# A change to a kernel

A Trainium2 kernel in Tile. Each change is traced through the code before it is run; then its result is given, and at the end why.

## The inputs

From the reference program:

~~~python
D_MODEL = 1024
BATCH = 1
SEQ = 2048
DEPTH = 2
N_EVEN = (DEPTH + 1) // 2
N_ODD = DEPTH // 2
NSA_HEADS = 8
NSA_KV_HEADS = 2
NSA_GROUP = NSA_HEADS // NSA_KV_HEADS
NSA_HEAD_DIM = 64
NSA_WIDTH = NSA_HEADS * NSA_HEAD_DIM
NSA_KV_WIDTH = NSA_KV_HEADS * NSA_HEAD_DIM
CMP_BLOCK = 32
CMP_STRIDE = 16
SLC_BLOCK = 64
SLC_TOPK = 8
WINDOW = 512
Q_BLOCK = 128
FORCE_BONUS = 1e4
NEG_INF = -1e30
SGU_GROUPS = 8
SGU_GROUP_DIM = 64
SGU_WIDTH = SGU_GROUPS * SGU_GROUP_DIM
SGU_CHUNK = 128
CONV_WIDTH = D_MODEL
CONV_KERNEL = 31
RMS_EPS = 1e-6
LN_EPS = 1e-5
EVEN_SPLIT_SIZES = (NSA_WIDTH, NSA_KV_WIDTH, NSA_KV_WIDTH, NSA_KV_WIDTH, NSA_KV_WIDTH,
                    NSA_KV_WIDTH, NSA_KV_WIDTH, 3 * NSA_HEADS, NSA_WIDTH,
                    SGU_WIDTH, SGU_WIDTH, SGU_WIDTH)
EVEN_IN_WIDTH = sum(EVEN_SPLIT_SIZES)
EVEN_MIX_WIDTH = NSA_WIDTH + SGU_WIDTH
kernel_name = "nsa_sgu_conformer_hybrid"
_first_inputs = setup_inputs
_narrow_inputs = setup_inputs
~~~

The reference program's inputs, by name, type and shape:

~~~text
x: float32 [1, 2048, 1024]
norm_pre: float32 [2, 1024]
norm_post: float32 [2, 1024]
even_w_in: float32 [1, 1024, 3352]
even_cmp_k_pe: float32 [1, 32, 64]
even_cmp_k_w1: float32 [1, 2048, 64]
even_cmp_k_w2: float32 [1, 64, 64]
even_cmp_v_pe: float32 [1, 32, 64]
even_cmp_v_w1: float32 [1, 2048, 64]
even_cmp_v_w2: float32 [1, 64, 64]
even_sgu_ln_g: float32 [1, 512]
even_sgu_ln_b: float32 [1, 512]
even_sgu_w: float32 [1, 8, 128, 128]
even_sgu_b: float32 [1, 8, 128]
even_w_out: float32 [1, 1024, 1024]
odd_w_in: float32 [1, 1024, 3072]
odd_dw_w: float32 [1, 31, 1024]
odd_dw_b: float32 [1, 1024]
odd_ln_g: float32 [1, 1024]
odd_ln_b: float32 [1, 1024]
odd_w_out: float32 [1, 1024, 1024]
~~~

## The kernel

This version passes the check below. Parts that the changes do not touch are left out, as marked.

~~~python
from contextlib import ExitStack
import concourse.bass as bass
import concourse.tile as tile
from concourse import mybir
from concourse.masks import make_identity
from concourse._compat import with_exitstack
F32 = mybir.dt.float32
F32R = mybir.dt.float32r
I32 = mybir.dt.int32
BF16 = mybir.dt.bfloat16
AF = mybir.ActivationFunctionType
ALU = mybir.AluOpType
AX = mybir.AxisListType
PSUM = bass.MemoryType.PSUM
DRAM = bass.MemoryType.DRAM
P = 128
S = 2048
D = 1024
KT = D // P
NT = S // P
HALF = 1024
NEG = -1e30
LOWEST = -3e38
PICKED = 1e30
TAPS = 31
RMS_EPS = 1e-6
LN_EPS = 1e-5
C_Q, C_KC, C_VC, C_KS, C_VS, C_KW, C_VW, C_G, C_ZA, C_U, C_V, C_ZB = (
    0, 512, 640, 768, 896, 1024, 1152, 1280, 1304, 1816, 2328, 2840)
def merge(a, na, b, nb):
    ia = ib = 0
    while a is not None or b is not None:
        if b is None or (a is not None and ia * nb <= ib * na):
            if next(a, merge) is merge:
                a = None
            ia += 1
        else:
            if next(b, merge) is merge:
                b = None
            ib += 1
class Trunk:
    def __init__(self, ctx, tc, args):
        self.tc, self.nc, self.a, self.ctx = tc, tc.nc, args, ctx
        self.n = 0
        self.turns = 0
    def name(self, s):
        self.n += 1
        return f"{s}_{self.n}"
    def pool(self, ctx, name, bufs=1, space=None):
        kw = {} if space is None else {"space": space}
        return ctx.enter_context(self.tc.tile_pool(name=name, bufs=bufs, **kw))
    def tile(self, pool, shape, dt, tag, bufs=None):
        kw = {} if bufs is None else {"bufs": bufs}
        return pool.tile(shape, dt, name=self.name(tag), tag=tag, **kw)
    def split(self, hi, lo, src, hi_eng, lo_eng):
        if hi_eng is self.nc.scalar:
            self.nc.scalar.copy(hi, src)
        else:
            hi_eng.tensor_copy(hi, src)
        lo_eng.tensor_tensor(lo, src, hi.bitcast(F32), ALU.subtract)
    def rstd(self, pool, out, mean_sq, eps):
        v = self.nc.vector
        shape = list(out.shape)
        x = self.tile(pool, shape, F32, "rs_x", 2)
        i = self.tile(pool, shape, I32, "rs_i", 2)
        t = self.tile(pool, shape, F32, "rs_t", 2)
        v.tensor_scalar(x, mean_sq, eps, None, ALU.add)
        v.tensor_scalar(i, x.bitcast(I32), 1, None, ALU.logical_shift_right)
        v.tensor_scalar(out.bitcast(I32), i, -1, 0x5F3759DF, ALU.mult, ALU.add)
        v.tensor_scalar(x, x, -0.5, None, ALU.mult)
        for _ in range(3):
            v.tensor_tensor(t, out, out, ALU.mult)
            v.tensor_tensor(t, t, x, ALU.mult)
            v.scalar_tensor_tensor(out, t, 1.5, out, ALU.add, ALU.mult)
    def load_w(self, pool, pieces):
        nc = self.nc
        n = sum(p.shape[1] for p in pieces)
        raw = self.tile(pool, [P, KT, n], F32, "wraw", 1)
# ... lines 79 to 83 left out
        hi = self.tile(pool, [P, KT, n], F32R, "whi")
        lo = self.tile(pool, [P, KT, n], F32R, "wlo")
        self.split(hi, lo, raw, nc.scalar, nc.gpsimd)
        return hi, lo
    def dense_T(self, w, c0, hs):
# ... lines 89 to 91 left out
        for hhi, hlo in hs:
            o = self.tile(self.ps, [P, 512], F32, "A")
            for k in range(KT):
                wk = slice(c0, c0 + P)
                nc.tensor.matmul(o, whi[:, k, wk], hhi[:, k], start=(k == 0), stop=False)
                nc.tensor.matmul(o, whi[:, k, wk], hlo[:, k], start=False, stop=False)
                nc.tensor.matmul(o, wlo[:, k, wk], hhi[:, k], start=False, stop=(k == KT - 1))
            outs.append(o)
        return outs
    def dense_N(self, out, h, t0, w, c0, n):
        nc = self.nc
        whi, wlo = w
        hhi, hlo = h
        for k in range(KT):
            nc.tensor.matmul(out, hhi[:, k, t0:t0 + P], whi[:, k, c0:c0 + n],
                             start=(k == 0), stop=False)
            nc.tensor.matmul(out, hhi[:, k, t0:t0 + P], wlo[:, k, c0:c0 + n],
                             start=False, stop=False)
            nc.tensor.matmul(out, hlo[:, k, t0:t0 + P], whi[:, k, c0:c0 + n],
                             start=False, stop=(k == KT - 1))
    def load_rows(self, pool, rows, tags=None, tag="xin", bufs=4):
        xs = []
        for j, r in enumerate(rows):
            if tags is None:
                x = self.tile(pool, [P, D], F32, tag, bufs)
            else:
                if j % 2 == 0:
                    pair = self.tile(pool, [P, 2, D], F32, tags[j // 2])
                x = pair[:, j % 2]
            self.nc.sync.dma_start(x, r)
            xs.append(x)
        return xs
    def normed_T(self, pool, xs, g, bufs, tags=("hhi", "hlo")):
        nc = self.nc
        hhi = self.tile(pool, [P, KT, 512], F32R, tags[0], bufs)
        hlo = self.tile(pool, [P, KT, 512], F32R, tags[1], bufs)
        ss = self.tile(pool, [P, 4], F32, "nss", 2)
        rs = self.tile(pool, [P, 4], F32, "nrs", 2)
        for j, x in enumerate(xs):
            junk = self.tile(pool, [P, D], BF16, "junk")
            nc.scalar.activation(junk, x, AF.Square, scale=1.0 / 32, accum_out=ss[:, j:j + 1])
        self.rstd(pool, rs, ss, RMS_EPS)
        for j, x in enumerate(xs):
            nc.vector.tensor_scalar(x, x, rs[:, j:j + 1], None, ALU.mult)
        for k in range(KT):
            pt = self.tile(self.ps, [P, 512], F32, "T", 2)
            for j in range(4):
                nc.tensor.transpose(pt[:, P * j:P * j + P], xs[j][:, P * k:P * k + P], self.ident)
            nc.scalar.activation(hhi[:, k], pt, AF.Copy, scale=g[:, k:k + 1])
            nc.vector.scalar_tensor_tensor(hlo[:, k], pt, g[:, k:k + 1], hhi[:, k].bitcast(F32),
                                           ALU.mult, ALU.subtract)
        return hhi, hlo
    def setup(self):
        nc, a = self.nc, self.a
        c = self.c = self.pool(self.ctx, "const")
        dr = self.dr = self.pool(self.ctx, "spill", 1, DRAM)
        self.q_d = dr.tile([2, 512, S], F32, name="q_d", tag="q_d")
        self.ksw_d = dr.tile([2, 256, S], F32, name="ksw_d", tag="ksw_d")
        self.vsw_d = dr.tile([S, 4, P], F32, name="vsw_d", tag="vsw_d")
        self.kvc_d = dr.tile([256, S], F32, name="kvc_d", tag="kvc_d")
        self.za_d = dr.tile([512, S], F32, name="za_d", tag="za_d")
        self.ab_d = dr.tile([D, S], F32, name="ab_d", tag="ab_d")
        self.x1_d = dr.tile([S, D], F32, name="x1_d", tag="x1_d")
        self.y_d = dr.tile([D, 8, 256], F32, name="y_d", tag="y_d")
        self.yc_d = dr.tile([D, 8, 256], F32, name="yc_d", tag="yc_d")
        self.z_d = dr.tile([D, 8, 256], F32, name="z_d", tag="z_d")
        self.dwr_d = dr.tile([D, 47], F32, name="dwr_d", tag="dwr_d")
        self.same = c.tile([P, 16], F32, name="same", tag="same")
        self.ident = c.tile([P, P], F32, name="ident", tag="ident")
        make_identity(nc, self.ident)
        nc.vector.tensor_reduce(self.same, self.ident.rearrange("q (j c) -> q c j", c=16), AX.X, ALU.add)
        self.gpre = c.tile([P, 2, KT], F32, name="gpre", tag="gpre")
    def load_gpre(self):
        for l in range(2):
            self.nc.sync.dma_start(self.gpre[:, l], self.a["norm_pre"][l].rearrange("(k p) -> p k", p=P))
    def setup_sgu(self, pool):
        nc, a = self.nc, self.a
        wn = self.tile(pool, [P, D], F32, "xin", 4).rearrange("p (g j) -> p g j", g=8)
# ... lines 170 to 172 left out
        self.sw_hi = pool.tile([P, 8, P], F32R, name="sw_hi", tag="sw_hi")
        self.sw_lo = pool.tile([P, 8, P], F32R, name="sw_lo", tag="sw_lo")
        for q in range(2):
            pt = self.tile(self.ps, [P, 512], F32, "T", 2)
# ... lines 177 to 180 left out
        self.sb = pool.tile([P, 8], F32, name="sb", tag="sb")
        nc.sync.dma_start(self.sb, a["even_sgu_b"][0].rearrange("g i -> i g"))
        self.sg = pool.tile([P, 2, 512], F32, name="sg", tag="sg")
# ... lines 184 to 186 left out
    def project(self, half):
        nc, a = self.nc, self.a
        W = a["even_w_in"][0]
# ... lines 190 to 192 left out
        rows = lambda s: [a["x"][0, r:r + P, :] for r in range(s, s + 512, P)]
# ... lines 194 to 201 left out
        def plain_T(w, c0, dst):
            for c, o in enumerate(self.dense_T(w, c0, hs)):
                st = self.tile(hp, [P, 512], F32, "stage", 4)
                nc.scalar.copy(st, o)
                nc.sync.dma_start(dst[:, t0 + 512 * c:t0 + 512 * c + 512], st)
        def split_T(w, c0, dst, f, scale):
            for c, o in enumerate(self.dense_T(w, c0, hs)):
                hi = self.tile(hp, [P, 512], F32R, "sthi", 2)
                lo = self.tile(hp, [P, 512], F32R, "stlo", 2)
                s = slice(t0 + 512 * c, t0 + 512 * c + 512)
                nc.scalar.mul(hi, o, scale)
                nc.vector.scalar_tensor_tensor(lo, o, scale, hi.bitcast(F32), ALU.mult, ALU.subtract)
                nc.sync.dma_start(dst[0, f:f + P, s], hi.bitcast(F32))
                nc.sync.dma_start(dst[1, f:f + P, s], lo.bitcast(F32))
        gvs = [self.tile(hp, [P, 4, 512], F32, "gv", 2) for _ in range(2)]
        wv.append(self.load_w(self.wp, [col(C_V + 256, 256)]))
        for i, w in enumerate(wv):
            for t in range(8):
                o = self.tile(self.ps, [P, 512], F32, "A")
# ... lines 221 to 227 left out
        for c in range(2):
            vhi = self.tile(hp, [P, 4, 512], F32R, "vhi")
            vlo = self.tile(hp, [P, 4, 512], F32R, "vlo")
            mv = self.tile(hp, [P, 4, 2], F32, "bmv", 2)
            rs = self.tile(hp, [P, 4], F32, "brs", 2)
            for t in range(4):
                st = self.tile(hp, [P, 6], F32, "bst", 2)
# ... lines 235 to 248 left out
            for g in range(8):
                o = self.tile(self.ps, [P, 512], F32, "A")
# ... lines 251 to 257 left out
        for t in range(8):
            o = self.tile(self.ps, [P, 512], F32, "A")
            self.dense_N(o[:, :280], hs[t // 4], P * (t % 4), w, 0, 280)
            kt = half * 8 + t
            st = self.tile(hp, [P, 4, P], F32R, "vstage", 2)
# ... lines 263 to 274 left out
        for i in range(4):
# ... lines 276 to 279 left out
            for c, o in enumerate(self.dense_T(wu, P * (i % 2), hs)):
                st = self.tile(hp, [P, 512], F32, "stage", 4)
                nc.scalar.activation(st, o, AF.Gelu_apprx_tanh)
                gu.append(st)
            for c, o in enumerate(self.dense_T(wz, P * (i % 2), hs)):
                st = gu[c]
                th = self.tile(hp, [P, 512], F32, "th", 2)
# ... lines 287 to 289 left out
                pt = self.tile(self.ps, [P, 512], F32, "T", 2)
# ... lines 291 to 296 left out
        for i in range(2):
            w = self.load_w(self.wp, [col(C_ZA + 256 * i, 256)])
            for j in range(2):
                f = 256 * i + P * j
                for c, o in enumerate(self.dense_T(w, P * j, hs)):
                    st = self.tile(hp, [P, 512], F32, "stage", 4)
                    th = self.tile(hp, [P, 512], F32, "th", 2)
# ... lines 304 to 307 left out
    def compress(self, pool):
# ... lines 309 to 312 left out
        w1s = self.tile(pool, [P, 2, 8, P], F32, "vlo")
        nc.gpsimd.memset(w1s, 0.0)
        for ty, nm in enumerate(("k", "v")):
            w2 = self.tile(pool, [P, P], F32, "w2")
            nc.gpsimd.memset(w2, 0.0)
            pe = self.tile(pool, [P, 32], F32, "pe")
# ... lines 319 to 322 left out
            o = self.tile(self.ps, [P, 512], F32, "A")
            src = self.tile(pool, [P, S], F32, "vhi")
            nc.sync.dma_start(src, self.kvc_d[P * ty:P * ty + P, :])
            w1d = a[f"even_cmp_{nm}_w1"][0].rearrange("(l d) e -> d l e", d=64)
            for l in range(32):
# ... lines 328 to 332 left out
                blk = self.tile(pool, [P, P], F32, "blk", 3)
                nc.vector.tensor_scalar(blk[:, :nb], src[:, l:l + 16 * nb - 15:16], pe[:, l:l + 1], None, ALU.add)
                nc.tensor.matmul(o[:, :nb], w1[:, l % 8], blk[:, :nb], start=(l == 0), stop=(l == 31))
            hs = self.tile(pool, [P, P], F32, "hs")
            th = self.tile(pool, [P, P], F32, "cth")
# ... lines 338 to 340 left out
            o2 = self.tile(self.ps, [P, 512], F32, "A")
# ... lines 342 to 354 left out
    def attention_consts(self, c):
        nc = self.nc
        self.winm = c.tile([P, 640], F32, name="winm", tag="winm")
# ... lines 358 to 362 left out
        self.cmpm = c.tile([P, 248], F32, name="cmpm", tag="cmpm")
# ... lines 364 to 367 left out
        self.rowok = c.tile([P, 1], F32, name="rowok", tag="rowok")
# ... lines 369 to 371 left out
        self.bonus = c.tile([P, NT, 32], F32, name="bonus", tag="bonus")
# ... lines 373 to 381 left out
    def load_q(self, qt):
        nc, ap = self.nc, self.ap_
        hi = self.tile(ap, [P, 8, P], F32R, "qhi", 3)
        lo = self.tile(ap, [P, 4, P], F32R, "qlo", 3)
        src = self.q_d[:, :, P * qt:P * qt + P].rearrange("y (h d) t -> y d h t", d=64)
        for g in range(2):
            r = slice(64 * g, 64 * g + 64)
            nc.sync.dma_start(hi[r].bitcast(F32), src[0])
            nc.sync.dma_start(lo[r].bitcast(F32), src[1, :, 4 * g:4 * g + 4])
        return hi, lo
    def load_kv(self, c):
        nc = self.nc
        s = slice(512 * c, 512 * c + 512)
        src = self.ksw_d[:, :, s].rearrange("x (y g d) t -> x g d y t", g=2, d=64)
        for g in range(2):
            r, q = slice(64 * g, 64 * g + 64), slice(64 - 64 * g, 128 - 64 * g)
            nc.sync.dma_start(self.K[r, :, g, s].bitcast(F32), src[0, g])
            nc.sync.dma_start(self.K[q, :, g, s].bitcast(F32), src[1, g])
        nc.sync.dma_start(self.V[:, 4 * c:4 * c + 4].bitcast(F32),
                          self.vsw_d[s].rearrange("(k p) y d -> p k y d", p=P))
    def scores(self, out, q, g, r, K, ks):
        nc = self.nc
        hi, lo = q
        rows = slice(64 * g, 64 * g + 64)
        nc.tensor.matmul(out, hi[:, 4 * g + r, :], K[:, g, ks], start=True, stop=False)
        nc.tensor.matmul(out, lo[rows, r, :], K[rows, g, ks], start=False, stop=True)
    def ttr(self, out, in0, mask, acc):
        self.nc.vector.tensor_tensor_reduce(out=out, in0=in0, in1=mask, scale=1.0, scalar=LOWEST,
                                            op0=ALU.add, op1=ALU.max, accum_out=acc)
    def stage_c(self, qt, g, q):
        nc, ap = self.nc, self.ap_
        Pc = self.tile(ap, [P, 4, P], F32, "Pc", 4)
        mx = self.tile(ap, [P, 4], F32, "cmx", 2)
        sm = self.tile(ap, [P, 4], F32, "csm", 2)
        o = self.tile(self.ps, [P, 4, P], F32, "A", 3)
# ... lines 417 to 429 left out
        if qt >= 4:
            pad = self.tile(ap, [P, 132], F32, "pad", 2)
            tmp = self.tile(ap, [P, P], F32, "ctmp", 2)
            imp = self.tile(ap, [P, 32], F32, "imp", 2)
            half = self.tile(ap, [P, 33], F32, "half", 2)
            top = self.tile(ap, [P, 8], F32, "top", 2)
            bm = self.tile(ap, [P, 32], F32, "bm", 4)
# ... lines 437 to 456 left out
    def stage_s(self, qt, g, pair, q, bm, out):
        nc, ap = self.nc, self.ap_
        mx = self.tile(ap, [P, 2, 2, 5], F32, "smx", 3)
        sm = self.tile(ap, [P, 2, 2], F32, "ssm", 3)
        nm = self.tile(ap, [P, 2, 2], F32, "nm", 3)
# ... lines 462 to 465 left out
        Ps = [self.tile(ap, [P, S], F32, "Ps", 4) for _ in range(2)]
        Pw = [self.tile(ap, [P, 640], F32, "Pw", 4) for _ in range(2)]
        out.append((Ps, Pw))
        for r in range(2):
# ... lines 470 to 472 left out
            for i, s in enumerate(range(w0, end, step)):
                o = self.tile(self.ps, [P, 512], F32, "A", 3)
# ... lines 475 to 480 left out
            for s in range(0, end, 512):
                e = min(s + 512, end)
                o = self.tile(self.ps, [P, 512], F32, "A", 3)
# ... lines 484 to 510 left out
    def stage_v(self, qt, g, pair, Pc, Ps, Pw):
        nc, ap = self.nc, self.ap_
        w0 = max(0, qt - 4)
        items = [([Pc[:, 2 * pair + r] for r in range(2)], self.Vc[:, g])]
        for k in range(w0, qt + 1):
            items.append(([Pw[r][:, P * (k - w0):P * (k - w0) + P] for r in range(2)], self.V[:, k, 2 + g]))
        for k in range(qt + 1):
            items.append(([Ps[r][:, P * k:P * k + P] for r in range(2)], self.V[:, k, g]))
        O = self.tile(self.ps, [P, 256], F32, "O", 1)
        def turn(i):
            two = items[i:i + 2]
            n = 256 * len(two)
            pt = self.tile(self.ps, [P, 512], F32, "T", 4)
            for j, (ps, _) in enumerate(two):
                for r in range(2):
                    c = 256 * j + P * r
                    nc.tensor.transpose(pt[:, c:c + P], ps[r], self.ident)
            hi = self.tile(ap, [P, 512], F32R, "pth", 5)
            lo = self.tile(ap, [P, 512], F32R, "ptl", 5)
            self.turns += 1
            if self.turns % 5:
                self.split(hi[:, :n], lo[:, :n], pt[:, :n], nc.scalar, nc.vector)
            else:
                raw = self.tile(ap, [P, 512], F32, "ptr", 2)
                nc.scalar.copy(raw[:, :n], pt[:, :n])
                nc.scalar.copy(hi[:, :n], pt[:, :n])
                nc.gpsimd.tensor_tensor(lo[:, :n], raw[:, :n], hi[:, :n].bitcast(F32), ALU.subtract)
            return hi, lo
        LAG = 6
        ready = {}
        for i in range(0, len(items) + LAG, 2):
            if i < len(items):
                ready[i] = turn(i)
            i -= LAG
            if i >= 0:
                hi, lo = ready.pop(i)
                for j, (_, v) in enumerate(items[i:i + 2]):
                    c = slice(256 * j, 256 * j + 256)
                    nc.tensor.matmul(O, v, hi[:, c], start=(i + j == 0), stop=False)
                    nc.tensor.matmul(O, v, lo[:, c], start=False, stop=(i + j == len(items) - 1))
            yield
        f = 256 * g + P * pair
        hd = lambda t: t.rearrange("(h d) t -> d h t", d=64)
        t = self.tile(ap, [64, 256], F32, "osum", 2)
        nc.scalar.copy(t, O[64:128, :])
        nc.vector.tensor_tensor(t, O[0:64, :], t, ALU.add)
        nc.sync.dma_start(hd(self.ab_d[f:f + P, P * qt:P * qt + P]), t.rearrange("d (h t) -> d h t", t=P))
        yield
    def attention(self):
        order = [*range(NT)]
        units = [(qt, g, p) for qt in order for g in range(2) for p in range(2)]
        q, c, loaded = {}, {}, [0]
        def front(i):
            if i >= len(units):
                return
            qt, g, p = units[i]
            if p == 0:
                if g == 0:
                    while loaded[0] <= qt // 4:
                        self.load_kv(loaded[0])
                        loaded[0] += 1
                    q[qt] = self.load_q(qt)
                c[qt, g] = self.stage_c(qt, g, q[qt])
        front(0)
        front(2)
        prev = None
        for i, (qt, g, p) in enumerate(units):
            if p == 0:
                front(i + 4)
            out = []
            n_s = 2 * (1 + (2 if qt >= 4 else 1) + (qt + 4) // 4)
            s = self.stage_s(qt, g, p, q[qt], c[qt, g][1], out)
            if prev is None:
                for _ in s:
                    pass
            else:
                pq = prev[0]
                n_v = (1 + pq + 1 + min(pq, 4) + 1 + 1) // 2 + 3
                merge(s, n_s, self.stage_v(*prev), n_v)
            prev = (qt, g, p, c[qt, g][0], *out[0])
        for _ in self.stage_v(*prev):
            pass
    def wout_pieces(self, W, raws, places):
        nc = self.nc
        w = {}
        for i in range(4):
            n, h = divmod(i, 2)
            raw = self.tile(*raws[i][:1], [P, 4, 512], F32, raws[i][1])
            nc.sync.dma_start(raw, W[512 * h:512 * h + 512, 512 * n:512 * n + 512]
                              .rearrange("(k p) n -> p k n", p=P))
            w[n, h] = [self.tile(pool, [P, 4, 512], F32R, tag) for pool, tag in places[i]]
            self.split(*w[n, h], raw, nc.scalar, nc.gpsimd)
        return w
    def out_project(self, lhs, w, gpost, scale, resid, write):
        nc, pool = self.nc, self.lp
        x = self.tile(pool, [P, D], F32, "x", 5)
        nc.sync.dma_start(x, resid)
        ss = self.tile(pool, [P, 2], F32, "oss", 2)
        rs = self.tile(pool, [P, 1], F32, "ors", 2)
        junk = self.tile(pool, [P, D], BF16, "junk")
        t = self.tile(pool, [P, D], F32, "yn")
        hhi, hlo = lhs
        ys = []
        for n in range(2):
            y = self.tile(self.ps, [P, 512], F32, "A")
            for k in range(KT):
                wh, wl = (part[:, k % 4] for part in w[n, k // 4])
                nc.tensor.matmul(y, hhi[:, k], wh, start=(k == 0), stop=False)
                nc.tensor.matmul(y, hhi[:, k], wl, start=False, stop=False)
                nc.tensor.matmul(y, hlo[:, k], wh, start=False, stop=(k == KT - 1))
            nc.scalar.activation(junk[:, 512 * n:512 * n + 512], y, AF.Square, scale=scale / 32,
                                 accum_out=ss[:, n:n + 1])
            ys.append(y)
        nc.vector.tensor_tensor(ss[:, 0:1], ss[:, 0:1], ss[:, 1:2], ALU.add)
        self.rstd(pool, rs, ss[:, 0:1], RMS_EPS)
        for n, y in enumerate(ys):
            c = slice(512 * n, 512 * n + 512)
            nc.vector.scalar_tensor_tensor(t[:, c], y, rs, gpost[:, c], ALU.mult, ALU.mult)
        nc.gpsimd.tensor_tensor(x, x, t, ALU.add)
        nc.sync.dma_start(write, x)
        return x
    def load_gpost(self, l, scale):
        g = self.tile(self.lp, [P, D], F32, "gpost")
        self.nc.sync.dma_start(g, self.a["norm_post"][l:l + 1, :].to_broadcast([P, D]))
        if scale != 1.0:
            self.nc.vector.tensor_scalar(g, g, scale, None, ALU.mult)
        return g
    def chunk_tags(self, c):
        return f"h{2 * c}", f"h{2 * c + 1}"
    def out1(self, inner):
        nc, a, lp = self.nc, self.a, self.lp
        w = self.wout_pieces(a["even_w_out"][0], [(lp, f"h{i}") for i in range(4)],
                             [[(inner, f"w{i}h"), (inner, f"w{i}l")] for i in range(4)])
        gpost = self.load_gpost(0, 1.0)
        hs, xs = [], []
        for i in range(NT):
            s = P * i
            raw = self.tile(lp, [P, 12, P], F32, ("wraw", "whiA", "wloA")[(i + 2) % 3])
            nc.sync.dma_start(raw[:, 0:8], self.ab_d[:, s:s + P].rearrange("(k p) t -> p k t", p=P))
            nc.sync.dma_start(raw[:, 8:12], self.za_d[:, s:s + P].rearrange("(k p) t -> p k t", p=P))
            nc.vector.tensor_tensor(raw[:, 0:4], raw[:, 0:4], raw[:, 8:12], ALU.mult)
            lhs = [self.tile(lp, [P, KT, P], F32R, "b4", 5) for _ in range(2)]
            self.split(*lhs, raw[:, 0:8], nc.scalar, nc.vector)
            if i in (4, 8):
                tags = self.chunk_tags(len(hs))
                norm = xs
                xs = []
            else:
                norm = None
            xs.append(self.out_project(lhs, w, gpost, 1.0, a["x"][0, s:s + P, :], self.x1_d[s:s + P, :]))
            if norm:
                hs.append(self.normed_T(lp, norm, self.gpre[:, 1], 1, tags))
        return hs
    def layer1_in(self, inner, half, hs, conv=None):
        nc, a, pool = self.nc, self.a, self.lp
        W = a["odd_w_in"][0]
        m0 = half * P
        by_phase = lambda t, c: t[:, :, 64 * c:64 * c + 64].rearrange("q p m -> q m p")
        flat = lambda t: t.rearrange("q (m p) -> q m p", p=8)
        self.piece = getattr(self, "piece", 0)
        def load(pieces):
            i, self.piece = self.piece, self.piece + 1
            raw = self.tile(pool, [P, KT, 256], F32, "wraw")
            o = 0
            for p in pieces:
                w = p.shape[1]
                nc.sync.dma_start(raw[:, :, o:o + w], p.rearrange("(k p) n -> p k n", p=P))
                o += w
            where, tag = ((pool, "A"), (inner, "B"))[i % 2]
            hi = self.tile(where, [P, KT, 256], F32R, "whi" + tag)
            lo = self.tile(where, [P, KT, 256], F32R, "wlo" + tag)
            self.split(hi, lo, raw, nc.scalar, nc.gpsimd)
            return hi, lo
        def gated(k):
            w = load([W[:, i * D + P * k:i * D + P * k + P] for i in range(2)])
            yt = self.tile(pool, [P, 8, P], F32, "b4", 5)
            th = self.tile(pool, [P, 2, 512], F32, "b4", 5)
            for c, o in enumerate(self.dense_T(w, P, hs)):
                nc.scalar.activation(th[:, c], o, AF.Tanh, scale=0.5)
            for c, o in enumerate(self.dense_T(w, 0, hs)):
                nc.vector.scalar_tensor_tensor(by_phase(yt, c), flat(th[:, c]), 1.0, flat(o),
                                               ALU.add, ALU.mult)
            nc.sync.dma_start(self.y_d[P * k:P * k + P, :, m0:m0 + P], yt)
        def zgate(k):
            w = load([W[:, 2 * D + P * k:2 * D + P * k + 256]])
            st = [self.tile(pool, [P, 8, P], F32, "b4", 5) for _ in range(2)]
            for c in range(2):
                th = self.tile(pool, [P, 2, 512], F32, "b4", 5)
                for j in range(2):
                    o, = self.dense_T(w, P * j, hs[c:c + 1])
                    nc.scalar.activation(th[:, j], o, AF.Tanh, scale=0.5)
                    nc.vector.scalar_tensor_tensor(by_phase(st[j], c), flat(th[:, j]), 1.0, flat(o),
                                                   ALU.add, ALU.mult)
            for j in range(2):
                nc.sync.dma_start(self.z_d[P * (k + j):P * (k + j) + P, :, m0:m0 + P], st[j])
        for k in range(KT):
            gated(k)
            if conv and k:
                conv(k - 1)
        zgate(0)
        if conv:
            conv(KT - 1)
        yield
        for k in range(2, KT, 2):
            zgate(k)
            yield
    def load_hs(self):
        return [self.normed_T(self.lp, self.load_rows(self.lp, [self.x1_d[r:r + P, :] for r in range(s, s + 512, P)],
                                                      tag="x", bufs=5),
                              self.gpre[:, 1], 1, self.chunk_tags(c))
                for c, s in enumerate((HALF, HALF + 512))]
    def conv_setup(self, c):
        nc, a = self.nc, self.a
        nq = 47
        dwn = self.tile(c, [P, D], F32, "xin", 4)[:TAPS]
        nc.sync.dma_start(dwn, a["odd_dw_w"][0])
        rev = self.tile(c, [TAPS, nq], F32, "rev")
# ... lines 728 to 730 left out
        dwr = self.tile(c, [P, KT, nq], F32, "dwr")
        for k in range(KT):
            o = self.tile(self.ps, [P, 512], F32, "A")
# ... lines 734 to 736 left out
    def conv_bias(self, pool, tmp):
        nc = self.nc
        b = self.tile(tmp, [P, KT], F32, "cb_in")
        nc.sync.dma_start(b, self.a["odd_dw_b"][0].rearrange("(k p) -> p k", p=P))
        out = self.tile(pool, [P, 8, KT], F32, "cb")
        o = self.tile(self.ps, [P, 512], F32, "A")
        for g in range(8):
            sel = self.tile(tmp, [P, 8, 16], F32, "cb_sel", 2)
            nc.vector.tensor_copy(sel, self.ident[:, None, 16 * g:16 * g + 16].to_broadcast([P, 8, 16]))
            nc.tensor.matmul(o[:, 8 * g:8 * g + 8], sel.rearrange("q p c -> q (p c)"), b, start=True, stop=True)
        nc.scalar.copy(out.rearrange("q g k -> q (g k)"), o[:, :64])
        self.cb = out
    def conv(self, pool, k):
        nc = self.nc
        nq = 47
        wt = self.tile(pool, [P, 8, 40], F32, "wt")
        for p in range(8):
            nc.sync.dma_start(wt[16 * p:16 * p + 16], self.dwr_d[P * k:P * k + P, 7 - p:nq - p]
                              .rearrange("(g c) q -> c g q", c=16))
        wh = self.tile(pool, [P, 8, 40], F32R, "wh", 2)
        wl = self.tile(pool, [P, 8, 40], F32R, "wl", 2)
        self.split(wh, wl, wt, nc.vector, nc.vector)
        cols = lambda t, g: t[:, g].bitcast(F32)[:, :, None].to_broadcast([P, 40, 16])
        chan = self.same[:, None, :].to_broadcast([P, 40, 16])
        shape = lambda t: t.rearrange("q j (x c) -> q (j x) c", c=16)
        by_row = lambda d, p: d[P * k:P * k + P, p, :].rearrange("(g c) m -> c g m", c=16)
        raw = self.tile(pool, [P, 8, 260], F32, "yraw")
        nc.gpsimd.memset(raw[:, :, 0:4], 0.0)
        for p in range(8):
            nc.sync.dma_start(raw[16 * p:16 * p + 16, :, 4:], by_row(self.y_d, p))
        hi = self.tile(pool, [P, 8, 260], F32R, "yhi")
        lo = self.tile(pool, [P, 8, 260], F32R, "ylo")
        for g2 in range(0, 8, 2):
            s2 = slice(g2, g2 + 2)
            self.split(hi[:, s2], lo[:, s2], raw[:, s2], nc.scalar, nc.vector)
            o = self.tile(self.ps, [P, 2, 256], F32, "A")
            for i in range(2):
                g = g2 + i
                ch = self.tile(pool, [P, 5, P], F32R, "ch", 2)
                cl = self.tile(pool, [P, 5, P], F32R, "cl", 2)
                nc.vector.tensor_tensor(shape(ch), cols(wh, g), chan, ALU.mult)
                nc.vector.tensor_tensor(shape(cl), cols(wl, g), chan, ALU.mult)
                n = 0
                for j in range(5):
                    s = slice(4 - j, 260 - j)
                    for w, y in ((ch, hi), (ch, lo), (cl, hi)):
                        nc.tensor.matmul(o[:, i], w[:, j], y[:, g, s], start=(n == 0), stop=(n == 14))
                        n += 1
                nc.scalar.activation(raw[:, g, 4:], o[:, i], AF.Identity, bias=self.cb[:, g, k:k + 1])
        for p in range(8):
            nc.sync.dma_start(by_row(self.yc_d, p), raw[16 * p:16 * p + 16, :, 4:])
    def layer1_consts(self):
        nc, a, pool = self.nc, self.a, self.lp
        cv = self.tile(pool, [P, 2, KT], F32, "cv")
        for i, nm in enumerate(("odd_ln_g", "odd_ln_b")):
            nc.sync.dma_start(cv[:, i], a[nm][0].rearrange("(k p) -> p k", p=P))
        self.hcv = self.tile(pool, [P, 2, KT], F32, "hcv")
        nc.vector.tensor_scalar(self.hcv, cv, 0.5, None, ALU.mult)
        self.mean1 = self.tile(pool, [P, P], F32, "mean1")
        nc.gpsimd.memset(self.mean1, 1.0 / D)
    def chunk2(self, d, c, q):
        h, p = c // 4, 2 * (c % 4)
        return d[512 * q:512 * q + 512, p:p + 2, P * h:P * h + P].rearrange("(k c) p m -> c k p m", c=P)
    def gated_norm(self, c):
        nc, pool = self.nc, self.lp
        v = nc.vector
        b4 = lambda: self.tile(pool, [P, 4, 256], F32, "b4", 5)
        wide = lambda t: t[:, None, :].to_broadcast([P, 4, 256])
        Y = [self.tile(pool, [P, 4, 256], F32, "x", 5) for _ in range(2)]
        for q in range(2):
            for i in range(4):
                h, p = c // 4, 2 * (c % 4)
                r = P * (4 * q + i)
                nc.sync.dma_start(Y[q][:, i].rearrange("c (p m) -> c p m", p=2),
                                  self.yc_d[r:r + P, p:p + 2, P * h:P * h + P])
        def mean(s):
            v.tensor_tensor(s[:, 0:2], s[:, 0:2], s[:, 2:4], ALU.add)
            v.tensor_tensor(s[:, 0], s[:, 0], s[:, 1], ALU.add)
            o = self.tile(self.ps, [P, 512], F32, "T", 2)
            nc.tensor.matmul(o[:, :256], self.mean1, s[:, 0], start=True, stop=True)
            return o[:, :256]
        s = b4()
        v.tensor_tensor(s, Y[0], Y[1], ALU.add)
        m = mean(s)
        sq = []
        for y in Y:
            v.tensor_tensor(y, y, wide(m), ALU.subtract)
            sq.append(b4())
            nc.scalar.activation(sq[-1], y, AF.Square)
        nc.gpsimd.tensor_tensor(sq[0], sq[0], sq[1], ALU.add)
        var = mean(sq[0])
        rs = self.tile(self.w2, [P, 256], F32, "lrs", 2)
        v.tensor_scalar(rs, var, LN_EPS, None, ALU.add)
        v.reciprocal(rs, rs)
        nc.scalar.sqrt(rs, rs)
        for q, y in enumerate(Y):
            z = b4()
            for i in range(4):
                h, p = c // 4, 2 * (c % 4)
                r = P * (4 * q + i)
                nc.sync.dma_start(z[:, i].rearrange("c (p m) -> c p m", p=2),
                                  self.z_d[r:r + P, p:p + 2, P * h:P * h + P])
            v.tensor_tensor(y, y, wide(rs), ALU.mult)
            for i in range(4):
                k = 4 * q + i
                nc.gpsimd.tensor_scalar(y[:, i], y[:, i], self.hcv[:, 0, k:k + 1], self.hcv[:, 1, k:k + 1],
                                        ALU.mult, ALU.add)
            t = b4()
            nc.scalar.activation(t, y, AF.Tanh)
            v.scalar_tensor_tensor(y, t, 1.0, y, ALU.add, ALU.mult)
            v.tensor_tensor(y, y, z, ALU.mult)
        return Y
    def gated_split(self, c, Y):
        nc = self.nc
        hi, lo = (self.tile(self.lp, [P, KT, 256], F32R, t) for t in self.chunk_tags(c % 2))
        for q, y in enumerate(Y):
            s = slice(4 * q, 4 * q + 4)
            self.split(hi[:, s], lo[:, s], y, nc.scalar, nc.vector)
        return hi, lo
    def out2(self, c, lhs, w, gpost):
        rows = lambda d: d.rearrange("(m p) d -> p m d", p=8)
        for i in range(2):
            h, p = c // 4, 2 * (c % 4) + i
            tok = lambda d: rows(d)[p, P * h:P * h + P, :]
            ts = slice(P * i, P * i + P)
            self.out_project([t[:, :, ts] for t in lhs], w, gpost, 0.5, tok(self.x1_d), tok(self.a["out"][0]))
    def tail(self):
        with ExitStack() as ctx:
            self.ps = self.pool(ctx, "ps2", 6, PSUM)
            lp = self.lp = self.pool(ctx, "late")
            with ExitStack() as c1:
                hs = self.out1(self.pool(c1, "o1"))
            inner = self.pool(ctx, "l1")
            self.layer1_consts()
            with ExitStack() as c2:
                self.conv_bias(lp, self.pool(c2, "cbs"))
            for _ in self.layer1_in(inner, 0, hs):
                pass
            c2 = ctx.enter_context(ExitStack())
            cp = self.pool(c2, "conv")
            z = self.layer1_in(inner, 1, self.load_hs(), lambda k: self.conv(cp, k))
            next(z)
            c2.close()
            wp = self.w2 = self.pool(ctx, "w2")
            next(z)
            Y = [self.gated_norm(0)]
            next(z)
            places = [[(wp, f"w{i}h"), (wp, f"w{i}l")] for i in range(3)] + [[(lp, "whiA"), (lp, "wloA")]]
            w = self.wout_pieces(self.a["odd_w_out"][0], [(lp, "wraw")] * 4, places)
            gpost = self.load_gpost(1, 0.5)
            Y.append(self.gated_norm(1))
            next(z)
            n = 8
            lhs = self.gated_split(0, Y[0])
            for c in range(n):
                if c + 1 < n:
                    nxt = self.gated_split(c + 1, Y[c + 1])
                if c + 2 < n:
                    Y.append(self.gated_norm(c + 2))
                self.out2(c, lhs, w, gpost)
                lhs = nxt
    def run(self):
        self.setup()
        mid = self.ctx.enter_context(ExitStack())
        c = self.pool(mid, "mid")
        self.Kc = c.tile([P, 2, P], F32R, name="Kc", tag="Kc")
        self.Vc = c.tile([P, 2, P], F32R, name="Vc", tag="Vc")
        self.gates = c.tile([P, NT, 24], F32, name="gates", tag="gates")
        with ExitStack() as ctx:
            self.ps = self.pool(ctx, "ps1", 4, PSUM)
            self.hp = self.pool(ctx, "hp")
            self.wp = self.pool(ctx, "wp", 2)
            for half in range(2):
                self.project(half)
            self.conv_setup(self.hp)
        with ExitStack() as ctx:
            kv = self.pool(ctx, "kv")
            self.K = kv.tile([P, 2, 2, S], F32R, name="K", tag="K")
            self.V = kv.tile([P, NT, 4, P], F32R, name="V", tag="V")
            with ExitStack() as c1:
                self.ps = self.pool(c1, "psa", 4, PSUM)
                self.ap_ = self.pool(c1, "attn")
                self.attention_consts(self.ap_)
                self.attention()
        mid.close()
        self.tail()
_INS = ["x", "norm_pre", "norm_post", "even_w_in", "even_cmp_k_pe", "even_cmp_k_w1", "even_cmp_k_w2",
        "even_cmp_v_pe", "even_cmp_v_w1", "even_cmp_v_w2", "even_sgu_ln_g", "even_sgu_ln_b",
        "even_sgu_w", "even_sgu_b", "even_w_out", "odd_w_in", "odd_dw_w", "odd_dw_b", "odd_ln_g",
        "odd_ln_b", "odd_w_out"]
@with_exitstack
def trunk_kernel(ctx: ExitStack, tc: tile.TileContext, args):
    Trunk(ctx, tc, args).run()
def kernel(**inputs):
# ... lines 931 to 935 left out
    for name in _INS:
        v = np.ascontiguousarray(inputs[name])
        arrays[f"in_{name}_dram"] = v
        args[name] = nc.dram_tensor(f"in_{name}_dram", v.shape, mybir.dt.from_np(v.dtype),
                                    kind="ExternalInput").ap()
    args["out"] = nc.dram_tensor("out_0_dram", (1, S, D), F32, kind="ExternalOutput").ap()
# ... lines 942 to 946 left out
~~~

## The check

Each version is built for the chip and then run in the instruction-level simulator with its race detector on. The run must end, and the outputs must be finite and agree with the reference within bounds. A version can fail by a data race, a semaphore race, a deadlock, NaN or inf, wrong values, a read of memory that it has not written, or a refusal by the build. The simulator fills memory that was never written with NaN and refuses most reads of bytes that still belong to an earlier tile. Tile gives a tile its slot at its first write; tiles of one tag take their slots in the order in which the code first writes them, while other ready work may be reordered; a deadlock over slots is found when the kernel is built. The race detector takes semaphore waits and drains, with what follows from them, as order. Queue order serves between TensorE's matmuls and transposes, except in the row-tile case below; on another engine it does not order a compute instruction's write after an earlier compute instruction's read, whatever the distance. It also counts as data races, when nothing orders them, two engines on one PSUM bank and 32-partition quadrant, reads included; two matmuls from different row tiles of one tiling mode into one bank and quadrant; and two Pool instructions in which different Q7 cores both read or both write the same 16 partitions, the cores being counted from each operand's start partition. A wait on an engine's compute instruction covers its earlier compute instructions. Most reads of SBUF or PSUM bytes last written under another tensor's name are refused, padding included.

## Change 1, to the kernel above

~~~diff
--- before.py
+++ after.py
@@ -27,6 +27,12 @@
 LN_EPS = 1e-5
 C_Q, C_KC, C_VC, C_KS, C_VS, C_KW, C_VW, C_G, C_ZA, C_U, C_V, C_ZB = (
     0, 512, 640, 768, 896, 1024, 1152, 1280, 1304, 1816, 2328, 2840)
+class Halves:
+    def __init__(self, parts):
+        self.parts = parts
+    def __getitem__(self, i):
+        p, k, *rest = i
+        return self.parts[k // 4][(p, k % 4, *rest)]
 def merge(a, na, b, nb):
     ia = ib = 0
     while a is not None or b is not None:
@@ -123,8 +129,9 @@
         return xs
     def normed_T(self, pool, xs, g, bufs, tags=("hhi", "hlo")):
         nc = self.nc
-        hhi = self.tile(pool, [P, KT, 512], F32R, tags[0], bufs)
-        hlo = self.tile(pool, [P, KT, 512], F32R, tags[1], bufs)
+        n = 2 * KT // len(tags)
+        parts = [self.tile(pool, [P, n, 512], F32R, t, bufs) for t in tags]
+        hhi, hlo = parts if len(tags) == 2 else (Halves(parts[0:2]), Halves(parts[2:4]))
         ss = self.tile(pool, [P, 4], F32, "nss", 2)
         rs = self.tile(pool, [P, 4], F32, "nrs", 2)
         for j, x in enumerate(xs):
@@ -590,10 +597,10 @@
             prev = (qt, g, p, c[qt, g][0], *out[0])
         for _ in self.stage_v(*prev):
             pass
-    def wout_pieces(self, W, raws, places):
+    def wout_pieces(self, W, raws, places, which=range(4), w=None):
         nc = self.nc
-        w = {}
-        for i in range(4):
+        w = w if w else {}
+        for i in which:
             n, h = divmod(i, 2)
             raw = self.tile(*raws[i][:1], [P, 4, 512], F32, raws[i][1])
             nc.sync.dma_start(raw, W[512 * h:512 * h + 512, 512 * n:512 * n + 512]
@@ -603,12 +610,6 @@
         return w
     def out_project(self, lhs, w, gpost, scale, resid, write):
         nc, pool = self.nc, self.lp
-        x = self.tile(pool, [P, D], F32, "x", 5)
-        nc.sync.dma_start(x, resid)
-        ss = self.tile(pool, [P, 2], F32, "oss", 2)
-        rs = self.tile(pool, [P, 1], F32, "ors", 2)
-        junk = self.tile(pool, [P, D], BF16, "junk")
-        t = self.tile(pool, [P, D], F32, "yn")
         hhi, hlo = lhs
         ys = []
         for n in range(2):
@@ -618,9 +619,17 @@
                 nc.tensor.matmul(y, hhi[:, k], wh, start=(k == 0), stop=False)
                 nc.tensor.matmul(y, hhi[:, k], wl, start=False, stop=False)
                 nc.tensor.matmul(y, hlo[:, k], wh, start=False, stop=(k == KT - 1))
+            ys.append(y)
+            yield
+        x = self.tile(pool, [P, D], F32, "x", 5)
+        nc.sync.dma_start(x, resid)
+        ss = self.tile(pool, [P, 2], F32, "oss", 2)
+        rs = self.tile(pool, [P, 1], F32, "ors", 2)
+        junk = self.tile(pool, [P, D], BF16, "junk")
+        t = self.tile(pool, [P, D], F32, "yn")
+        for n, y in enumerate(ys):
             nc.scalar.activation(junk[:, 512 * n:512 * n + 512], y, AF.Square, scale=scale / 32,
                                  accum_out=ss[:, n:n + 1])
-            ys.append(y)
         nc.vector.tensor_tensor(ss[:, 0:1], ss[:, 0:1], ss[:, 1:2], ALU.add)
         self.rstd(pool, rs, ss[:, 0:1], RMS_EPS)
         for n, y in enumerate(ys):
@@ -628,7 +637,7 @@
             nc.vector.scalar_tensor_tensor(t[:, c], y, rs, gpost[:, c], ALU.mult, ALU.mult)
         nc.gpsimd.tensor_tensor(x, x, t, ALU.add)
         nc.sync.dma_start(write, x)
-        return x
+        yield x
     def load_gpost(self, l, scale):
         g = self.tile(self.lp, [P, D], F32, "gpost")
         self.nc.sync.dma_start(g, self.a["norm_post"][l:l + 1, :].to_broadcast([P, D]))
@@ -636,10 +645,10 @@
             self.nc.vector.tensor_scalar(g, g, scale, None, ALU.mult)
         return g
     def chunk_tags(self, c):
-        return f"h{2 * c}", f"h{2 * c + 1}"
+        return [f"h{4 * c + i}" for i in range(4)]
     def out1(self, inner):
         nc, a, lp = self.nc, self.a, self.lp
-        w = self.wout_pieces(a["even_w_out"][0], [(lp, f"h{i}") for i in range(4)],
+        w = self.wout_pieces(a["even_w_out"][0], [(lp, f"h{i}") for i in range(4, 8)],
                              [[(inner, f"w{i}h"), (inner, f"w{i}l")] for i in range(4)])
         gpost = self.load_gpost(0, 1.0)
         hs, xs = [], []
@@ -657,7 +666,8 @@
                 xs = []
             else:
                 norm = None
-            xs.append(self.out_project(lhs, w, gpost, 1.0, a["x"][0, s:s + P, :], self.x1_d[s:s + P, :]))
+            *_, x = self.out_project(lhs, w, gpost, 1.0, a["x"][0, s:s + P, :], self.x1_d[s:s + P, :])
+            xs.append(x)
             if norm:
                 hs.append(self.normed_T(lp, norm, self.gpre[:, 1], 1, tags))
         return hs
@@ -701,19 +711,15 @@
                     nc.scalar.activation(th[:, j], o, AF.Tanh, scale=0.5)
                     nc.vector.scalar_tensor_tensor(by_phase(st[j], c), flat(th[:, j]), 1.0, flat(o),
                                                    ALU.add, ALU.mult)
+                    yield
             for j in range(2):
                 nc.sync.dma_start(self.z_d[P * (k + j):P * (k + j) + P, :, m0:m0 + P], st[j])
         for k in range(KT):
             gated(k)
             if conv and k:
                 conv(k - 1)
-        zgate(0)
-        if conv:
-            conv(KT - 1)
-        yield
-        for k in range(2, KT, 2):
-            zgate(k)
-            yield
+        for k in range(0, KT, 2):
+            yield from zgate(k)
     def load_hs(self):
         return [self.normed_T(self.lp, self.load_rows(self.lp, [self.x1_d[r:r + P, :] for r in range(s, s + 512, P)],
                                                       tag="x", bufs=5),
@@ -797,69 +803,85 @@
     def chunk2(self, d, c, q):
         h, p = c // 4, 2 * (c % 4)
         return d[512 * q:512 * q + 512, p:p + 2, P * h:P * h + P].rearrange("(k c) p m -> c k p m", c=P)
-    def gated_norm(self, c):
+    def gated_norm(self, c, slots, hand):
         nc, pool = self.nc, self.lp
         v = nc.vector
         b4 = lambda: self.tile(pool, [P, 4, 256], F32, "b4", 5)
         wide = lambda t: t[:, None, :].to_broadcast([P, 4, 256])
-        Y = [self.tile(pool, [P, 4, 256], F32, "x", 5) for _ in range(2)]
-        for q in range(2):
+        if c < 2:
+            Y = [self.tile(pool, [P, 4, 256], F32, "x", 5) for _ in range(2)]
+        else:
+            y = self.tile(slots[0], [P, 8, 256], F32, slots[1])
+            Y = [y[:, 0:4], y[:, 4:8]]
+        h, p = c // 4, 2 * (c % 4)
+        def load(dst, src, q):
             for i in range(4):
-                h, p = c // 4, 2 * (c % 4)
                 r = P * (4 * q + i)
-                nc.sync.dma_start(Y[q][:, i].rearrange("c (p m) -> c p m", p=2),
-                                  self.yc_d[r:r + P, p:p + 2, P * h:P * h + P])
-        def mean(s):
+                nc.sync.dma_start(dst[:, i].rearrange("c (p m) -> c p m", p=2),
+                                  src[r:r + P, p:p + 2, P * h:P * h + P])
+        def fold(s):
             v.tensor_tensor(s[:, 0:2], s[:, 0:2], s[:, 2:4], ALU.add)
             v.tensor_tensor(s[:, 0], s[:, 0], s[:, 1], ALU.add)
+        def mean(s):
             o = self.tile(self.ps, [P, 512], F32, "T", 2)
             nc.tensor.matmul(o[:, :256], self.mean1, s[:, 0], start=True, stop=True)
             return o[:, :256]
+        for q in range(2):
+            load(Y[q], self.yc_d, q)
+        yield
         s = b4()
         v.tensor_tensor(s, Y[0], Y[1], ALU.add)
+        fold(s)
         m = mean(s)
+        yield
         sq = []
         for y in Y:
             v.tensor_tensor(y, y, wide(m), ALU.subtract)
             sq.append(b4())
             nc.scalar.activation(sq[-1], y, AF.Square)
         nc.gpsimd.tensor_tensor(sq[0], sq[0], sq[1], ALU.add)
+        yield
+        fold(sq[0])
         var = mean(sq[0])
+        yield
         rs = self.tile(self.w2, [P, 256], F32, "lrs", 2)
         v.tensor_scalar(rs, var, LN_EPS, None, ALU.add)
         v.reciprocal(rs, rs)
         nc.scalar.sqrt(rs, rs)
+        yield
+        if c < 2:
+            zs = [b4(), b4()]
+        else:
+            z = self.tile(pool, [P, 8, 256], F32, f"h{6 + c % 2}")
+            zs = [z[:, 0:4], z[:, 4:8]]
+        for q in range(2):
+            load(zs[q], self.z_d, q)
+        ts = []
         for q, y in enumerate(Y):
-            z = b4()
-            for i in range(4):
-                h, p = c // 4, 2 * (c % 4)
-                r = P * (4 * q + i)
-                nc.sync.dma_start(z[:, i].rearrange("c (p m) -> c p m", p=2),
-                                  self.z_d[r:r + P, p:p + 2, P * h:P * h + P])
             v.tensor_tensor(y, y, wide(rs), ALU.mult)
             for i in range(4):
                 k = 4 * q + i
-                nc.gpsimd.tensor_scalar(y[:, i], y[:, i], self.hcv[:, 0, k:k + 1], self.hcv[:, 1, k:k + 1],
-                                        ALU.mult, ALU.add)
-            t = b4()
-            nc.scalar.activation(t, y, AF.Tanh)
+                nc.scalar.activation(y[:, i], y[:, i], AF.Identity, scale=self.hcv[:, 0, k:k + 1],
+                                     bias=self.hcv[:, 1, k:k + 1])
+            ts.append(b4())
+            nc.scalar.activation(ts[q], y, AF.Tanh)
+        yield
+        for y, t, z in zip(Y, ts, zs):
             v.scalar_tensor_tensor(y, t, 1.0, y, ALU.add, ALU.mult)
-            v.tensor_tensor(y, y, z, ALU.mult)
-        return Y
-    def gated_split(self, c, Y):
-        nc = self.nc
-        hi, lo = (self.tile(self.lp, [P, KT, 256], F32R, t) for t in self.chunk_tags(c % 2))
+            nc.gpsimd.tensor_tensor(y, y, z, ALU.mult)
+        yield
+        hi, lo = (self.tile(pool, [P, KT, 256], F32R, f"h{2 * (c % 2) + i}") for i in range(2))
         for q, y in enumerate(Y):
             s = slice(4 * q, 4 * q + 4)
-            self.split(hi[:, s], lo[:, s], y, nc.scalar, nc.vector)
-        return hi, lo
-    def out2(self, c, lhs, w, gpost):
+            self.split(hi[:, s], lo[:, s], y, nc.scalar, nc.gpsimd)
+        hand[c] = hi, lo
+        yield
+    def out2(self, c, i, lhs, w, gpost):
         rows = lambda d: d.rearrange("(m p) d -> p m d", p=8)
-        for i in range(2):
-            h, p = c // 4, 2 * (c % 4) + i
-            tok = lambda d: rows(d)[p, P * h:P * h + P, :]
-            ts = slice(P * i, P * i + P)
-            self.out_project([t[:, :, ts] for t in lhs], w, gpost, 0.5, tok(self.x1_d), tok(self.a["out"][0]))
+        h, p = c // 4, 2 * (c % 4) + i
+        tok = lambda d: rows(d)[p, P * h:P * h + P, :]
+        ts = slice(P * i, P * i + P)
+        return self.out_project([t[:, :, ts] for t in lhs], w, gpost, 0.5, tok(self.x1_d), tok(self.a["out"][0]))
     def tail(self):
         with ExitStack() as ctx:
             self.ps = self.pool(ctx, "ps2", 6, PSUM)
@@ -875,26 +897,43 @@
             c2 = ctx.enter_context(ExitStack())
             cp = self.pool(c2, "conv")
             z = self.layer1_in(inner, 1, self.load_hs(), lambda k: self.conv(cp, k))
-            next(z)
+            step = lambda g, n=1: [next(g, None) for _ in range(n)]
+            step(z, 2)
+            self.conv(cp, KT - 1)
             c2.close()
             wp = self.w2 = self.pool(ctx, "w2")
-            next(z)
-            Y = [self.gated_norm(0)]
-            next(z)
+            n = 8
+            hand = {}
+            own = [None] * 2 + [(lp, "wraw"), (inner, "whiB"), (inner, "wloB"), (lp, "h4"), (lp, "h5"), (lp, "wraw")]
+            ln = [self.gated_norm(c, own[c], hand) for c in range(n)]
             places = [[(wp, f"w{i}h"), (wp, f"w{i}l")] for i in range(3)] + [[(lp, "whiA"), (lp, "wloA")]]
-            w = self.wout_pieces(self.a["odd_w_out"][0], [(lp, "wraw")] * 4, places)
+            zs = lambda: step(z)
+            l = lambda c: c < n and step(ln[c])
+            step(z, 2)
+            l(0), zs(), l(0), zs(), l(0), l(1), l(1), zs()
+            wout = lambda which, w=None: self.wout_pieces(self.a["odd_w_out"][0], [(lp, "wraw")] * 4, places, which, w)
+            w = wout(range(3))
+            l(0), l(1), zs(), l(0), l(1), zs(), l(0), l(1), zs(), l(0), l(1), zs()
+            wout([3], w)
             gpost = self.load_gpost(1, 0.5)
-            Y.append(self.gated_norm(1))
-            next(z)
-            n = 8
-            lhs = self.gated_split(0, Y[0])
+            l(2), zs(), l(1), zs(), l(2), zs(), zs()
+            l(0), l(2), l(2), l(3), l(3), l(4)
             for c in range(n):
-                if c + 1 < n:
-                    nxt = self.gated_split(c + 1, Y[c + 1])
-                if c + 2 < n:
-                    Y.append(self.gated_norm(c + 2))
-                self.out2(c, lhs, w, gpost)
-                lhs = nxt
+                t = [self.out2(c, i, hand[c], w, gpost) for i in range(2)]
+                step(t[0])
+                l(c + 2)
+                l(c + 1)
+                l(c + 3)
+                step(t[0])
+                l(c + 2)
+                step(t[0])
+                step(t[1])
+                l(c + 3)
+                l(c + 2)
+                step(t[1])
+                l(c + 4)
+                step(t[1])
+                l(c + 5)
     def run(self):
         self.setup()
         mid = self.ctx.enter_context(ExitStack())
~~~

### Trace

1. Hunks in order.
- `Halves`, `normed_T`: with four tags, `hhi`/`hlo` become pairs of [P,4,512] F32R tiles indexed by `k // 4`.
- `wout_pieces`: loads a chosen subset `which` into a shared dict.
- `out_project`: becomes a generator; `x`, `ss`, `rs`, `junk`, `t` move after the matmuls on PSUM tag "A".
- `chunk_tags`, `out1`: tags h0..h7; weight staging moves to h4..h7.
- `layer1_in`: `zgate` yields after each (c, j); `conv(KT - 1)` moves to `tail`.
- `gated_norm`: eight stages; `Y` lives in "x" or in `own[c]`, `z` in "b4" or h6/h7, `hi`/`lo` in h0..h3; the affine moves to ScalarE, the `z` product and the low split to GpSimd.
- `out2`, `tail`: a hand interleave of `zs()`, `l(c)`, `wout` and `out_project`.

2. Do `Halves` index correctly? `hhi[:, k]` gives `parts[k // 4][:, k % 4]`, and n = 16 // 4 = 4. `dense_T` uses `hhi[:, k]` only. `dense_N` slices three indices but serves `project`, whose call is left out. h tags are now 8 × 8 KiB against 4 × 16 KiB before, so the space is equal.

3. When do the stores of `zgate` run? Each `zgate` yields 4 times, so 16 in all, and its `dma_start(self.z_d...)` lines come after the fourth yield, on the next step. For half 0, `for _ in ...: pass` exhausts the generator, so every store is traced. For half 1, count the steps:
- `step(z, 2)` twice: 1–4.
- The line `l(0), zs(), ...`: 5–7.
- After `wout(range(3))`: 8–11.
- `l(2), zs(), l(1), zs(), l(2), zs(), zs()`: 12–15.

The total is 15. Recount of the last line: `zs` follows `l(2)`, follows `l(1)`, then appears twice after `l(2)`, which is four. The loop over `c` holds no `zs()`.

4. What do 15 steps cover? Steps 1–4 are zgate(0), stored on step 5. Steps 5–8 are zgate(2), stored on step 9. Steps 9–12 are zgate(4), stored on step 13. Steps 13–15 are (c0,j0), (c0,j1), (c1,j0) of zgate(6). The (c1,j1) part needs step 16 and the stores need step 17. Does step 1 yield earlier or later? It runs all `gated(k)` and `conv(0..6)`, then reaches the first yield of zgate(0), so the numbering holds. Rows 768–1023 of `z_d`, columns m0 = 128..255, are never stored.

5. Who reads them? `load(zs[q], self.z_d, q)` with h = c // 4 = 1 for c = 4..7, and q = 1, reads r = 128·(4..7). Rows 768 and 896 at `P*h:P*h+P` are the unstored region. Nothing printed writes `z_d` elsewhere. The first such read is stage 6 of `ln[4]`. Its steps are 1 before the loop, then `l(c+4)` at c=0 (2), `l(c+3)` twice at c=1 (3, 4), `l(c+2)` three times at c=2 (5, 6, 7), and `l(c+1)` at c=3 (8). The read is traced at c=2 and touches DRAM that was never written.

6. Does a slot deadlock come first, at build? Trace "b4", 5 slots. Notation: st, th for `zgate`; s, sq, z, t for `gated_norm`.
- Steps 1–2: th_c0, st0, st1 (3). `conv(7)` uses other tags. Step 3 writes th_c1 after th_c0 is free; step 4 ends its reads.
- `l(0)` stage 1 takes "x". Step 5 stores st and starts zgate(2): th, st0'. Stage 2 takes s0 (3). Step 6 adds st1' (s0 frees after its matmul), and th_c0 ends. Held: st0', st1'.
- `l(0)` stage 3: sq0a, sq0b; sq0b frees at the GpSimd add. `l(1)` stages 1, 2: s1, transient. Step 7: th_c1. Held: st0', st1', sq0a, th (4).
- `l(0)` stage 4 frees sq0a. `l(1)` stage 3 takes two: peak 5, then sq1a stays. Step 8 ends th.
- `l(0)` stage 5; `l(1)` stage 4 frees sq1a. Step 9 stores, then holds th and st0'' (2).
- `l(0)` stage 6 takes z, z, t, t: 4 more, which makes 6 against 5 slots.

7. Follow that sixth tile. Write order: st0', st1' are released by the step 9 stores, and th, st0'', z0a, z0b, t0a fill five slots. t0b, written by `nc.scalar.activation(ts[q], y, AF.Tanh)`, needs a release. th is read last at step 10, (c0,j1), traced later. That step writes `th[:, 1]` and then runs `scalar_tensor_tensor(by_phase(st[j], c), flat(th[:, j]), ...)`, the first write of st1''. In tag order st1'' is first written after t0b, so th cannot free before t0b has a slot. st0'' frees only at the step 13 store, which needs c1 work and th_c1, also after t0b in order.

8. Can z0a or t0a free earlier? Stage 7 for q=0 runs `v.scalar_tensor_tensor(y, t, 1.0, y, ...)` and `nc.gpsimd.tensor_tensor(y, y, z, ...)`. It needs only t0a, z0a and `Y[0]`, and writes no new "b4" tile. Ready work may be reordered, so t0a and z0a free and t0b gets a slot. This cycle closes.

9. Next, `l(1)` stage 5, step 10 (st1'', th frees), `l(0)` stage 7 frees all four. `l(1)` stage 6 takes 4 with st0'', st1'' held: 6 again. z1a, z1b, t1a fill five, and stage 7 of `ln[1]` for q=0 frees two in the same way. Step 11 takes th_c1. `l(2)` stage 2 and zgate(6) then stay within five. The unfinished st tiles of zgate(6) have writers but no reader, and are released after their writers.

10. Other single-slot tags. `wout(range(3))` stages through "wraw" after zgate(2)'s load, each freed by its split. `wout([3])` writes whiA/wloA. Pieces in half 1 number 12..23, and zgate(0,2,4,6) are 20..23, so A, B, A, B. zgate(4) holds A until step 12, whose matmuls need no later "A" weight tile. However, `ln[2]` takes "wraw" for `Y` at the first `l(2)`, before zgate(6) writes its `raw` in "wraw" at step 13.

11. Follow that. zgate(6)'s `raw` waits for Y2's release, which is stage 8 of `ln[2]` (the split reads `y`). Stage 8 needs stage 3's `sq.append(b4())` tiles. Those are first written at `l(0), l(2), l(2), ...`, after steps 13–15 in code order. Steps 13–15 first-write th, st0, st1 and th_c1 in "b4". Those writes read `o` from `dense_T(w, ...)`, which needs `raw`. So Y2 release needs sq2; sq2 follows zgate(6)'s th in tag order; th needs `raw`; `raw` needs Y2's release. Order check: `l(2)` stage 1, step 12, `l(1)`, step 13, `l(2)` stage 2, whose s2 already follows th of step 13. `self.tile(slots[0], [P, 8, 256], F32, slots[1])` and `self.tile(pool, [P, KT, 256], F32, "wraw")` pass no `bufs`, and `lp` has one buffer. Stage 6 of `ln[2]` also needs h6, held by `hs` until zgate(6)'s matmuls. The cycle is closed with no way out.

12. Weighing. The "wraw"/"b4" cycle is certain and is found when the kernel is built, before any run. The unwritten `z_d` read of step 5 would come only in simulation. The forecast is a deadlock.

Verdict before the run: it deadlocks (chance of passing: 2 in 100).

### Result

The version deadlocked.

~~~text
DeadlockException: Deadlock detected!
Tile h6_4350_23096 (needed by I-23097, InstDMACopy from kernel.py::820) is waiting for a slot of tag 'h6' of pool 'late' (bufs=1); all of that tag's slots are held by h6_3952_19733.
Tile h7_4382_23317 (needed by I-23318, InstDMACopy from kernel.py::820) is waiting for a slot of tag 'h7' of pool 'late' (bufs=1); all of that tag's slots are held by h7_3953_19734.
Tile h4_4374_23241 (needed by I-23242, InstDMACopy from kernel.py::820) is waiting for a slot of tag 'h4' of pool 'late' (bufs=1); all of that tag's slots are held by h4_3950_19731.
Tile h5_4406_23462 (needed by I-23463, InstDMACopy from kernel.py::820) is waiting for a slot of tag 'h5' of pool 'late' (bufs=1); all of that tag's slots are held by h5_3951_19732.
Tile x_4366_23212 (needed by I-23213, InstDMACopy from kernel.py::625) is waiting for a slot of tag 'x' of pool 'late' (bufs=5); all of that tag's slots are held by x_4262_22495, x_4263_22496, x_4276_22583, x_4277_22584, x_4353_23119.
Tile h0_4334_22988 (needed by I-22990, InstTensorCopy from kernel.py::63) is waiting for a slot of tag 'h0' of pool 'late' (bufs=1); all of that tag's slots are held by h0_3925_19633.
Tile h2_4345_23058 (needed by I-23060, InstTensorCopy from kernel.py::63) is waiting for a slot of tag 'h2' of pool 'late' (bufs=1); all of that tag's slots are held by h2_3927_19635.
Tile wraw_4322_22891 (needed by I-22892, InstDMACopy from kernel.py::687) is waiting for a slot of tag 'wraw' of pool 'late' (bufs=1); all of that tag's slots are held by wraw_4320_22849.
If the tiles on a line above must be live at the same time, raise bufs= for their tag or give some of them another tag.
  line 981, in kernel: with tile.TileContext(nc, schedule_with_timeline_sim=True) as tc:
~~~

## Trying a fix

Step 11 found it: wraw_4322, the line 687 load of zgate(6), waits behind wraw_4320, the Y of ln[2]; the h0 to h7 lines follow. Two more z steps before l(2) cure this and the shortfall of steps 3 to 5.

~~~diff
--- before.py
+++ after.py
@@ -910,5 +910,5 @@
             zs = lambda: step(z)
             l = lambda c: c < n and step(ln[c])
-            step(z, 2)
+            step(z, 4)
             l(0), zs(), l(0), zs(), l(0), l(1), l(1), zs()
             wout = lambda which, w=None: self.wout_pieces(self.a["odd_w_out"][0], [(lp, "wraw")] * 4, places, which, w)
~~~

Step 13 now precedes `wout([3], w)` and `l(2)`, so zgate(6) loads before ln[2] takes "wraw". The steps total 17, so its stores are traced and h0 to h7 are released before any later writer. "b4" demand still passes five slots at stage 6, but stage 7 and the z stores free slots without new "b4" tiles. The remaining risk is a race or a bound hidden by the deadlock; success is likely. Chance of passing: 88 in 100.

The patched version passed the check.

The run confirms that two more steps remove the deadlock and that all 17 fit; the patched version was not run on a chip. The patch cures the fault and keeps the change. It gives up interleave: two projection steps of `z` are now traced ahead of `ln[0]`. "the h0 to h7 lines" is too wide: the message has such lines for h0, h2, h4, h5, h6 and h7. The run does not test the missing `z_d` stores separately.

## Why change 1 failed

The rule comes from the build's message: a tag with `bufs=1` passes its slot on only when the holder is released, so a borrower must not wait for a later writer of the same tag.

Before the change, `gated_norm` kept `Y` in "x" and `z` in "b4". In this part of `tail`, "wraw" then held only weight pieces, and each was released by its own `self.split`. With the change, the `Y` of `ln[2]` holds "wraw" until its split, which needs its `z` in "h6"; `hs` holds "h6" until the matmuls of zgate(6), and their weights wait for "wraw".

On a chip. The build stops while the instructions are being ordered, so no program exists and nothing reaches a chip.

The trace in hindsight. Steps 10 and 11 decided it, and they hold. Step 11 closed the cycle mainly through the first-write order of "b4"; the message prints no "b4" line, so that leg rests on the stated rule alone. The message shows the h6 leg, which step 11 named in one sentence. The counts hold: 15 steps traced, 17 needed. The unwritten `z_d` read of steps 3–5 was never reached by a run, and the patched version traces those stores. The exact "b4" counts of steps 6–9 were not tested, because the patched interleave is shifted; its own count at stage 6 also passes five slots, and it builds. Step 2 leaned on left-out lines of `project`: the `normed_T` call there, with its tags, is not printed. One call of `dense_N` is printed, `self.dense_N(o[:, :280], hs[t // 4], P * (t % 4), w, 0, 280)`, so if "whose call is left out" means `dense_N`, it is wrong.

To carry over. When generators are interleaved by hand and a long-lived tile borrows a `bufs=1` tag, number the steps and check that no user of that tag that is first written after the borrower is needed, directly or through other tags, for the borrower's release. Also count the `next` calls against the yields, plus one for code after the last yield.
